# A change to a kernel

A Trainium2 kernel in Tile for eight cores. Each change is traced through the code before it is run; then its result is given, and at the end why.

## The inputs

From the reference program:

~~~python
D_MODEL = 2048
BATCH = 1
SEQ = 256
DEPTH = 2
CHUNK = 64
N_MIXERS = 2
N_A = (DEPTH + N_MIXERS - 1) // N_MIXERS
N_B = DEPTH // N_MIXERS
A_HEADS = 16
A_HEAD_DIM = D_MODEL // A_HEADS
A_LEFT_CHUNKS = 8
A_PAD = A_LEFT_CHUNKS * CHUNK
A_BAND = (A_LEFT_CHUNKS + 1) * CHUNK
A_REL_CLIP = 128
B_HEADS = 8
B_QK_DIM = D_MODEL // (2 * B_HEADS)
B_V_DIM = 2 * B_QK_DIM
Q_BLOCK = 128
T5_BUCKETS = 32
T5_MAX_DIST = 128
D_FF = 4 * D_MODEL
EPS = 1e-6
NEG_INF = -1e30
kernel_name = "hybrid_chunkband_diffattn_sqrelu_trunk"
_drawn_inputs = setup_float32
def setup_float32(seed: int = 0) -> dict:
    key = jax.random.key(0)
    ks = jax.random.split(key, 12)
    f32 = jnp.float32
    x = jax.random.normal(ks[0], (BATCH, SEQ, D_MODEL), f32)
    norm_g = 1.0 + 0.05 * jax.random.normal(ks[1], (DEPTH, 4, D_MODEL), f32)
    a_w_qkv = jax.random.normal(ks[2], (N_A, D_MODEL, 3 * D_MODEL), f32) * D_MODEL ** -0.5
    a_w_o = jax.random.normal(ks[3], (N_A, D_MODEL, D_MODEL), f32) * D_MODEL ** -0.5
    a_rel_bias = 0.5 * jax.random.normal(ks[4], (N_A, 2 * A_REL_CLIP + 1, A_HEADS), f32)
    b_w_qkv = jax.random.normal(ks[5], (N_B, D_MODEL, 3 * D_MODEL), f32) * D_MODEL ** -0.5
    b_w_o = jax.random.normal(ks[6], (N_B, D_MODEL, D_MODEL), f32) * D_MODEL ** -0.5
    b_lambda = 0.1 * jax.random.normal(ks[7], (N_B, 4, B_QK_DIM), f32)
    b_subln_g = 1.0 + 0.05 * jax.random.normal(ks[8], (N_B, B_V_DIM), f32)
    t5_bias = 0.5 * jax.random.normal(ks[9], (T5_BUCKETS, B_HEADS), f32)
    w_up = jax.random.normal(ks[10], (DEPTH, D_MODEL, D_FF), f32) * D_MODEL ** -0.5
    w_down = jax.random.normal(ks[11], (DEPTH, D_FF, D_MODEL), f32) * D_FF ** -0.5
    return {"x": x, "norm_g": norm_g, "a_w_qkv": a_w_qkv, "a_w_o": a_w_o,
            "a_rel_bias": a_rel_bias, "b_w_qkv": b_w_qkv, "b_w_o": b_w_o,
            "b_lambda": b_lambda, "b_subln_g": b_subln_g, "t5_bias": t5_bias,
            "w_up": w_up, "w_down": w_down}
def setup_float32(seed=0):
    import zlib
    import numpy as np
    out = dict(_drawn_inputs(seed))
    spreads = {}
    factors = {}
    for name, (base, spread) in spreads.items():
        noise = np.random.default_rng([zlib.crc32(name.encode()), seed]).standard_normal(out[name].shape)
        drawn = base * np.exp(spread * noise) if base else spread * noise
        out[name] = jnp.asarray(drawn.astype(out[name].dtype))
    for name, factor in factors.items():
        out[name] = (out[name] * factor).astype(out[name].dtype)
    return out
def setup_inputs():
    return {k: jnp.asarray(v).astype(jnp.bfloat16) for k, v in setup_float32(0).items()}
~~~

## The kernel

This version passes the check below.

~~~python
import math
import numpy as np
import concourse.bass as bass
from concourse import mybir
from concourse.masks import make_identity
F32 = mybir.dt.float32
BF = mybir.dt.bfloat16
ALU = mybir.AluOpType
ACT = mybir.ActivationFunctionType
AX = mybir.AxisListType
D = 2048
EPS = 1e-6
NEG = -1e30
GROUPS = [list(range(8))]
ALL = ("core_a", "core_b", "hbm")
T5_RUNS = [(0, 165, 15), (165, 192, 14), (192, 210, 13), (210, 224, 12), (224, 233, 11),
           (233, 240, 10), (240, 244, 9), (244, 248, 8), (248, 249, 7), (249, 250, 6),
           (250, 251, 5), (251, 252, 4), (252, 253, 3), (253, 254, 2), (254, 255, 1),
           (255, 256, 0), (256, 257, 17), (257, 258, 18), (258, 259, 19), (259, 260, 20),
           (260, 261, 21), (261, 262, 22), (262, 263, 23), (263, 267, 24), (267, 271, 25),
           (271, 278, 26), (278, 287, 27), (287, 301, 28), (301, 319, 29), (319, 346, 30),
           (346, 383, 31)]
def input_shard_spec():
    return {
        "a_w_o": (None, ALL, None),
        "b_w_o": (None, ALL, None),
        "a_rel_bias": (None, None, ALL),
        "t5_bias": (None, ALL),
        "w_up": (None, None, ALL),
        "w_down": (None, ALL, None),
    }
def kernel(tc, ins, outs):
    nc = tc.nc
    from contextlib import ExitStack
    with ExitStack() as es:
        _body(tc, nc, ins, outs, es)
def _body(tc, nc, ins, outs, es):
    out = outs[0]
    const = es.enter_context(tc.sbuf_pool(name="const", bufs=1))
    wpool = es.enter_context(tc.sbuf_pool(name="wts", bufs=1))
    work = es.enter_context(tc.sbuf_pool(name="work", bufs=2))
    dram = es.enter_context(tc.tile_pool(name="dram", bufs=1, space=bass.MemoryType.DRAM))
    psb = es.enter_context(tc.psum_pool(name="psb", bufs=4))
    psa = es.enter_context(tc.psum_pool(name="psa", bufs=3))
    psn = es.enter_context(tc.psum_pool(name="psn", bufs=1))
    nc.scalar.preload_act_table_set("natural_log_exp_and_others")
    xs = [work.tile([128, D], BF, tag="po", name=f"x_{h}") for h in range(2)]
    nc.sync.dma_start(out=xs[0][:, 0:1024], in_=ins["x"][0, 0:128, 0:1024])
    g_raw = const.tile([128, 128], BF, name="g_raw")
    nc.scalar.dma_start(out=g_raw[:], in_=ins["norm_g"].rearrange("l i (c p) -> (l i c) p", p=128))
    nc.scalar.dma_start(out=xs[0][:, 1024:2048], in_=ins["x"][0, 0:128, 1024:2048])
    rb = const.tile([1, 257, 2], BF, name="rb")
    nc.scalar.dma_start(out=rb[:], in_=ins["a_rel_bias"][:, :, :])
    pid = nc.sync.partition_id()
    inflight = []
    moved = [0]
    T_LOAD = 11.5
    def wload(dst, src, depth):
        i = nc.sync.dma_start(out=dst, in_=src)
        if len(inflight) >= depth:
            tc.add_manual_dep(i.ins, inflight[-depth].ins.name,
                              mybir.DependencyInfo(mybir.DependencyClass.Sync, mybir.DependencyReason.DATA),
                              reason="pace weight loads")
        inflight.append(i)
        moved[0] += 1
    def avail():
        m = moved[0]
        return T_LOAD + 0.82 * m + 0.1 * max(0, m - 20) + 0.2 * max(0, m - 36) + 0.9
    wq, wv, wo, wu, wd, at = {}, {}, {}, {}, {}, {}
    x16 = []
    def load_attn(layer, depth):
        nm = "a" if layer == 0 else "b"
        src = ins[f"{nm}_w_qkv"][0].rearrange("(c p) (j n) -> p c j n", p=128, j=3)
        wq[layer], wv[layer] = [], []
        for i in range(4):
            t = wpool.tile([128, 4, 2, 256], BF, tag="wq", bufs=8, name=f"wq{layer}_{i}")
            for j in range(2):
                wload(t[:, :, j, :], src[:, 4 * i:4 * i + 4, j, bass.ds(pid * 256, 256)], depth)
            wq[layer].append(t)
            at["q", layer, i] = avail()
            if (layer, i) == (0, 2):
                nc.sync.dma_start(out=xs[1][:], in_=ins["x"][0, 128:256, :])
                moved[0] += 2
        for i in range(4):
            t = wpool.tile([128, 4, 256], BF, tag="wv", bufs=8, name=f"wv{layer}_{i}")
            wload(t[:], src[:, 4 * i:4 * i + 4, 2, bass.ds(pid * 256, 256)], depth)
            wv[layer].append(t)
            at["v", layer, i] = avail()
        for h in range(2 if layer == 0 else 0):
            t = work.tile([128, 256], BF, tag="x16", bufs=2, name=f"x16_{h}")
            nc.sync.dma_start(out=t[:], in_=ins["x"][0, bass.ds(pid * 16 + 128 * h, 16), :].rearrange(
                "t (b f) -> (t b) f", b=8))
            x16.append(t)
        t = wpool.tile([128, 2, D], BF, tag="wo", bufs=2, name=f"wo{layer}")
        for n in range(2):
            for k in range(2):
                wload(t[:, k, n * 1024:(n + 1) * 1024],
                      ins[f"{nm}_w_o"][0, k * 128:(k + 1) * 128, n * 1024:(n + 1) * 1024], depth)
        wo[layer] = t
        at["o", layer] = avail()
    def load_up(layer, i, depth):
        src = ins["w_up"][layer].rearrange("(c p) n -> p c n", p=128)
        t = wpool.tile([128, 16, 256], BF, tag="wm", bufs=8, name=f"wu{layer}_{i}")
        for j in range(4):
            wload(t[:, 4 * j:4 * j + 4, :], src[:, 4 * j:4 * j + 4, i * 256:(i + 1) * 256], depth)
        wu[layer, i] = t
        at["u", layer, i] = avail()
    def load_down(layer, i, depth):
        src = ins["w_down"][layer].rearrange("(k p) n -> p k n", p=128)
        t = wpool.tile([128, 8, 512], BF, tag="wm", bufs=8, name=f"wd{layer}_{i}")
        for j in range(4):
            wload(t[:, 2 * j:2 * j + 2, :], src[:, 2 * j:2 * j + 2, i * 512:(i + 1) * 512], depth)
        wd[layer, i] = t
        at["d", layer, i] = avail()
    load_attn(0, 5)
    idb = const.tile([128, 128], BF, name="idb")
    make_identity(nc, idb[:])
    flip = const.tile([128, 128], BF, name="flip")
    nc.gpsimd.memset(flip[:], 0.0)
    nc.gpsimd.affine_select(out=flip[:], in_=flip[:], compare_op=ALU.not_equal, fill=1.0,
                            base=-127, pattern=[[1, 128]], channel_multiplier=1)
    ones = const.tile([128, 128], BF, name="ones")
    nc.vector.memset(ones[:], 1.0 / D)
    onec = const.tile([128, 1], BF, name="onec")
    nc.vector.memset(onec[:], 1.0 / 256)
    one128 = const.tile([128, 128], F32, name="one128")
    nc.vector.memset(one128[:], 1.0)
    def gb(l, i):
        return gT[:, 4 * l + i, :].unsqueeze(2).broadcast_to([128, 16, 16])
    def bt(r):
        return r[:].unsqueeze(1).broadcast_to([128, 16, 16])
    epsc = const.tile([128, 1], F32, name="epsc")
    nc.vector.memset(epsc[:], EPS)
    def rsqrt(r, st, eps=None):
        nc.scalar.activation(r, st, ACT.Ln, bias=epsc[:] if eps is None else eps)
        nc.scalar.activation(r, r, ACT.Exp, scale=-0.5)
    sel8 = const.tile([128, 8, 128], BF, name="sel8")
    nc.vector.memset(sel8[:], 0.0)
    wz = const.tile([128, 512], BF, name="wz")
    nc.vector.memset(wz[:], 0.0)
    def keep_warm(n):
        for k in range(n):
            pw = psb.tile([128, 512], F32, tag="b", name="pw")
            nc.tensor.matmul(pw[:], lhsT=wz[:, 0:128], rhs=wz[:], start=True, stop=True)
    keep_warm(5)
    gp = psn.tile([128, 128], BF, tag="n", name="gp")
    nc.tensor.transpose(gp[:], g_raw[:], idb[:])
    gT = const.tile([128, 8, 16], F32, name="gT")
    nc.vector.tensor_copy(gT[:].rearrange("p a c -> p (a c)"), gp[:])
    def behind(i, j):
        tc.add_manual_dep(i.ins, j.ins.name,
                          mybir.DependencyInfo(mybir.DependencyClass.NoSync, mybir.DependencyReason.DATA),
                          reason="order")
    order = {}
    def first_norm(h):
        x = xs[h]
        yield (0.0, 0.0, 0, 9.5 + 9.0 * h)
        ya = [work.tile([128, 8, 128], BF, tag="ag", bufs=6, name="y0") for _ in range(2)]
        ss = work.tile([128, 2], F32, tag="ss", name="ss")
        for q in range(4):
            yield (0.26, 0.0, 0, 11.4 + 8.8 * h + 0.6 * (q // 2))
            pt = psb.tile([128, 4, 128], BF, tag="b", name="px")
            for k in range(4):
                c = 4 * q + k
                nc.tensor.transpose(pt[:, k, :], x[:, c * 128:(c + 1) * 128], idb[:])
            s = slice(4 * (q % 2), 4 * (q % 2) + 4)
            if q != 1:
                order["y0", h] = nc.vector.tensor_tensor(
                    out=ya[q // 2][:, s, :], in0=pt[:],
                    in1=gT[:, 0, 4 * q:4 * q + 4].unsqueeze(2).broadcast_to([128, 4, 128]), op=ALU.mult)
            else:
                for k in range(4):
                    i = nc.scalar.activation(ya[0][:, 4 + k, :], pt[:, k, :], ACT.Copy, scale=gT[:, 0, 4 + k:5 + k])
        for j in range(2):
            junk = work.tile([128, 1024], BF, tag="xn", bufs=1, name="junk")
            k = nc.scalar.activation(junk[:], x[:, j * 1024:(j + 1) * 1024], ACT.Square, accum_out=ss[:, j:j + 1])
            if j == 0:
                behind(k, i)
        r = work.tile([128, 1], F32, tag="r0", name="r0")
        nc.vector.tensor_tensor(out=r[:], in0=ss[:, 0:1], in1=ss[:, 1:2], op=ALU.add)
        nc.scalar.activation(r[:], r[:], ACT.Ln, bias=epsc[:], scale=1.0 / D)
        nc.scalar.activation(r[:], r[:], ACT.Exp, scale=-0.5)
        dg = work.tile([128, 128], F32, tag="dg", bufs=1, name="dg")
        nc.vector.tensor_scalar(dg[:], idb[:], r[:], None, op0=ALU.mult)
        R = work.tile([128, 8, 16], F32, tag="R", bufs=4, name="R")
        spawn(5 + h, spread(dg, R, h))
        return (lambda c: ya[c // 8][:, c % 8, :]), R
    def spread(dg, R, h):
        yield (0.3, 0.0, 0, 16.5 + 9.5 * h)
        pr = psn.tile([128, 128], F32, tag="n", name="pr")
        nc.tensor.matmul(pr[:], lhsT=one128[:], rhs=dg[:], start=True, stop=True)
        nc.vector.tensor_copy(R[:].rearrange("p r t -> p (r t)"), pr[:])
    res, msq, U = [None] * 2, [None] * 2, [None] * 2
    def residual(h):
        yield (0.13, 0.0, 2.6, 26.0 + 1.5 * h)
        px = psn.tile([128, 2, 16, 8], BF, tag="n", name="px16")
        for e in range(2):
            nc.tensor.transpose(px[:, e].rearrange("p t b -> p (t b)"), x16[h][:, e * 128:(e + 1) * 128], idb[:])
        t = const.tile([128, 16, 16], F32, name=f"res{h}")
        nc.vector.tensor_copy(t[:].rearrange("p (b e) t -> p e t b", e=2), px[:])
        res[h] = t
        sq = work.tile([128, 16, 16], BF, tag="sq", bufs=1, name="sq")
        nc.vector.tensor_tensor(out=sq[:], in0=t[:], in1=t[:], op=ALU.mult)
        yield (0.42, 1.2, 2.6, 0)
        st = psn.tile([128, 16], F32, tag="n", name="st0")
        for c in range(16):
            nc.tensor.matmul(st[:], lhsT=ones[:], rhs=sq[:, c, :], start=(c == 0), stop=(c == 15))
        m = const.tile([128, 3, 16], F32, name=f"msq{h}")
        nc.vector.tensor_copy(m[:, 2, :], st[:])
        msq[h] = m
        set_u(h, 0, 2)
    def set_u(h, l, i):
        u = const.tile([128, 16, 16], F32, name=f"U{h}_{l}_{i}", tag=f"U{h}")
        nc.gpsimd.tensor_tensor(out=u[:], in0=res[h][:], in1=gb(l, i), op=ALU.mult)
        U[h] = u
    def gather(src, r, h):
        dst = [work.tile([128, 8, 8, 16], BF, tag="ag", bufs=6, name="ag") for _ in range(2)]
        R = work.tile([128, 8, 16], F32, tag="R", bufs=4, name="R")
        with tc.collective(replica_groups=GROUPS, shared_outs=[d[:] for d in dst] + [R[:]], sems=3,
                           stream=f"g{h}") as cc:
            n = [cc.remote_dma_broadcast_einops(
                dst[j][:].rearrange("p r c t -> p r (c t)"), src[j][:].rearrange("p c t -> p (c t)"),
                remote_sem=cc.sems[j], repeat="R p f -> S p R f") for j in range(2)]
            n.append(cc.remote_dma_broadcast_einops(R[:], r[:], remote_sem=cc.sems[2], repeat="R p f -> S p R f"))
            for j, d in enumerate(dst + [R]):
                cc.wait_inc(cc.sems[j], n[j], acquire=[d[:]], expected_ns=2000)
        return (lambda c: dst[c // 8][:, :, c % 8, :]), R
    def exchange(po, h):
        dst = [work.tile([128, 1536], BF, tag="rxa", name="rxa"), work.tile([128, 512], BF, tag="rxb", name="rxb")]
        with tc.collective(replica_groups=GROUPS, shared_outs=[d[:] for d in dst], sems=2, stream=f"a{h}") as cc:
            n = [0, 0]
            for lo, hi in ((0, 1024), (1024, 1536), (1536, 2048)):
                j, off = (1, 1536) if lo == 1536 else (0, 0)
                n[j] += cc.remote_dma_broadcast_einops(
                    dst[j][:, lo - off:hi - off], po[:, lo:hi],
                    remote_sem=cc.sems[j], rearrange="R (S t) f -> S (R t) f")
            for j in range(2):
                cc.wait_inc(cc.sems[j], n[j], acquire=[dst[j][:]], expected_ns=2000)
        return dst
    def add_norm(rx, h, l, gi, nxt, after, lat):
        yst = psn.tile([128, 19, 16], F32, tag="n", name="y")
        y, st = yst[:, 0:16, :], yst[:, 16:19, :]
        yg = work.tile([128, 16, 16], F32, tag="yg", name="yg")
        S = work.tile([128, 3, 16, 16], BF, tag="S", name="S")
        V = work.tile([128, 16, 16], F32, tag="V", name="V")
        for j, (a, b) in enumerate(((0, 12), (12, 16))):
            s = slice(a, b)
            shape = [128, b - a, 16]
            yield (0.028 * (b - a), lat if j == 0 else 1.2, 0, 0)
            for c in range(a, b):
                nc.tensor.matmul(y[:, c, :], lhsT=rx[j][:, (c - a) * 128:(c - a + 1) * 128], rhs=sel[:],
                                 start=True, stop=True)
            sq = nc.scalar.activation(S[:, 0, s, :], y[:, s, :], ACT.Square)
            if j == 1 and (l, h, gi) == (0, 0, 1):
                for e in exps:
                    behind(e, sq)
            nc.vector.tensor_tensor(out=yg[:, s, :], in0=y[:, s, :],
                                    in1=gT[:, 4 * l + gi, s].unsqueeze(2).broadcast_to(shape), op=ALU.mult)
            if nxt:
                nc.vector.scalar_tensor_tensor(out=S[:, 1, s, :], in0=res[h][:, s, :], scalar=2.0, in1=yg[:, s, :],
                                               op0=ALU.mult, op1=ALU.mult)
                if j == 0:
                    nc.scalar.activation(S[:, 2, s, :], yg[:, s, :], ACT.Square)
                else:
                    nc.vector.tensor_tensor(out=S[:, 2, s, :], in0=yg[:, s, :], in1=yg[:, s, :], op=ALU.mult)
                nc.gpsimd.tensor_tensor(out=V[:, s, :], in0=yg[:, s, :],
                                        in1=gT[:, 4 * nxt[0] + nxt[1], s].unsqueeze(2).broadcast_to(shape),
                                        op=ALU.mult)
        yield (0.42, 1.2, 0, 0)
        for c in range(16):
            nc.tensor.matmul(st[:, 0:3, :], lhsT=ones[:], rhs=S[:, :, c, :], start=(c == 0), stop=(c == 15))
        r1 = work.tile([128, 2, 16], F32, tag="r1", name="r1")
        nc.scalar.activation(r1[:, 1, :], st[:, 0, :], ACT.Ln, bias=epsc[:])
        nc.scalar.activation(r1[:, 0, :], r1[:, 1, :], ACT.Exp, scale=-0.5)
        r1b = r1[:, 0, :].unsqueeze(1).broadcast_to([128, 16, 16])
        out_y = None
        if nxt:
            nc.scalar.activation(r1[:, 1, :], r1[:, 1, :], ACT.Exp, scale=-1.0)
            m = msq[h]
            yield (0.0, 0.75, 0, 0)
            i = nc.vector.tensor_tensor(out=V[:], in0=V[:], in1=r1b, op=ALU.mult)
            if (l, h, gi) == (1, 0, 1):
                both["V"] = i
                if "a" in both:
                    behind(i, both["a"])
            nc.vector.tensor_tensor(out=m[:, 0:2, :], in0=st[:, 1:3, :], in1=r1[:], op=ALU.mult)
            q = work.tile([128, 16], F32, tag="q", name="q")
            hg = [work.tile([128, 8, 16], BF, tag="hg", bufs=4, name="hg") for _ in range(2)]
            nc.vector.tensor_tensor(out=hg[0][:], in0=V[:, 0:8, :], in1=U[h][:, 0:8, :], op=ALU.add)
            nc.vector.tensor_reduce(out=q[:], in_=m[:].rearrange("p k t -> p t k"), axis=AX.X, op=ALU.add)
            nc.vector.tensor_tensor(out=hg[1][:], in0=V[:, 8:16, :], in1=U[h][:, 8:16, :], op=ALU.add)
            nc.vector.tensor_scalar(m[:, 2, :], q[:], 0.0, None, op0=ALU.max)
            yield (0.0, 1.2, 0, 0)
            r2 = work.tile([128, 16], F32, tag="r2", name="r2")
            rsqrt(r2[:], m[:, 2, :])
            out_y = gather(hg, r2, h)
        def update():
            nc.gpsimd.tensor_tensor(out=yg[:], in0=yg[:], in1=r1b, op=ALU.mult)
            nc.gpsimd.tensor_tensor(out=res[h][:], in0=res[h][:], in1=yg[:], op=ALU.add)
            if after:
                set_u(h, *after)
        return out_y, update
    use = {}
    def used(kind, l, i):
        use[kind, l, i] = use.get((kind, l, i), 0) + 1
        if l == 0 and use[kind, l, i] == 2:
            (load_up if kind == "u" else load_down)(1, i, 3)
    for i in range(4):
        load_up(0, i, 4)
    for i in range(4):
        load_down(0, i, 4)
    load_attn(1, 3)
    kT = [const.tile([128, 2, 256], BF, name=f"kT{l}") for l in range(2)]
    vv = [const.tile([128, 2, 256], BF, name=f"vv{l}") for l in range(2)]
    def qk(y, l, h, lat, update):
        yT, R = y
        pq = psb.tile([128, 4, 128], F32, tag="b", name="pq")
        for c in range(16):
            if c == 8 and l:
                update()
            yield (0.27, lat if c == 0 else 0.3 if c == 8 and l else 0.0, 3, at["q", l, c // 4] if l == 0 else 0)
            for m in range(4):
                nc.tensor.matmul(pq[:, m, :], lhsT=wq[l][c // 4][:, c % 4, m // 2, (m % 2) * 128:(m % 2 + 1) * 128],
                                 rhs=yT(c), start=(c == 0 and m == 0), stop=(c == 15 and m == 3),
                                 skip_group_check=True)
        qT = work.tile([128, 2, 128], BF, tag="qT", name="qT")
        rt = R[:].rearrange("p r t -> p (r t)")
        for m in range(2):
            nc.vector.scalar_tensor_tensor(out=qT[:, m, :], in0=pq[:, m, :], scalar=128 ** -0.5, in1=rt,
                                           op0=ALU.mult, op1=ALU.mult)
            nc.vector.tensor_tensor(out=kT[l][:, m, h * 128:(h + 1) * 128], in0=pq[:, 2 + m, :], in1=rt, op=ALU.mult)
        spawn(7 + 2 * l + h, values(y, l, h))
        return qT
    def values(y, l, h):
        yT, R = y
        pv = psb.tile([128, 2, 128], F32, tag="b", name="pv")
        for c in range(16):
            if c % 2 == 0:
                yield (0.27, 0.0, 2.5, at["v", l, c // 4] if l == 0 else 0)
            for m in range(2):
                nc.tensor.matmul(pv[:, m, :], lhsT=wv[l][c // 4][:, c % 4, m * 128:(m + 1) * 128],
                                 rhs=yT(c), start=(c == 0 and m == 0), stop=(c == 15 and m == 1),
                                 skip_group_check=True)
        vT = work.tile([128, 2, 128], BF, tag="vT", name="vT")
        nc.vector.tensor_tensor(out=vT[:], in0=pv[:],
                                in1=R[:].rearrange("p r t -> p (r t)").unsqueeze(1).broadcast_to([128, 2, 128]),
                                op=ALU.mult)
        yield (0.13, 1.0, 1, 0)
        pt = psa.tile([128, 256], BF, tag="a", name="vt")
        for m in range(2):
            nc.tensor.transpose(pt[:, m * 128:(m + 1) * 128], vT[:, m, :], idb[:])
        nc.scalar.activation(vv[l][:, h, :], pt[:], ACT.Copy)
        if (l, h) == (1, 1):
            keep_warm(2)
    exps = [None] * 2
    def softmax(qT, l, h):
        nk = 128 * (h + 1)
        nm = work.tile([128, 2], F32, tag="nm", name="nm")
        p = work.tile([128, 2, 256], BF, tag="p", name="p")
        sm = work.tile([128, 2], F32, tag="sm", name="sm")
        ri = work.tile([128, 2], F32, tag="ri", name="ri")
        for m in range(2):
            yield (0.15 + 0.1 * h, 0.95 if m == 0 else 0.25, 1, 0)
            ps = psa.tile([128, 256], F32, tag="a", name="ps")
            mm = [(flip[:], tb[:, m if l == 0 else 2, 256 - nk:]), (qT[:, m, :], kT[l][:, m, :nk])]
            for i, (a, b) in enumerate(mm[::-1] if (l, h) == (0, 0) else mm):
                nc.tensor.matmul(ps[:, :nk], lhsT=a, rhs=b, start=(i == 0), stop=(i == 1))
            nc.vector.tensor_reduce(out=nm[:, m:m + 1], in_=ps[:, :nk], axis=AX.X, op=ALU.max, negate=True)
            exps[m] = nc.scalar.activation(p[:, m, :nk], ps[:, :nk], ACT.Exp, bias=nm[:, m:m + 1], accum_out=sm[:, m:m + 1])
        if l:
            return p, sm, ri, nk
        for m in range(2):
            yield (0.0, 0.45 + 0.2 * h, 1, 0)
            nc.vector.reciprocal(ri[:, m:m + 1], sm[:, m:m + 1])
            nc.vector.tensor_scalar(p[:, m, :nk], p[:, m, :nk], ri[:, m:m + 1], None, op0=ALU.mult)
        return p, ri, nk
    def attn_a(qT, l, h):
        p, ri, nk = yield from softmax(qT, l, h)
        pT = work.tile([128, 2, 2, 128], BF, tag="pT", name="pT")
        for m in range(2):
            yield (0.07 * (h + 1), 0.15 if m == 0 else 0.4, 1, 0)
            pt = psa.tile([128, 2, 128], BF, tag="a", name="pt")
            for k in range(h + 1):
                nc.tensor.transpose(pt[:, k, :], p[:, m, k * 128:(k + 1) * 128], idb[:])
            if m == 0:
                nc.vector.tensor_copy(pT[:, m, :h + 1, :], pt[:, :h + 1, :])
            else:
                nc.scalar.activation(pT[:, m, :h + 1, :], pt[:, :h + 1, :], ACT.Copy)
        po = psa.tile([128, 2, 128], F32, tag="a", name="po")
        oT = work.tile([128, 2, 128], BF, tag="oT", name="oT")
        yield (0.14 * (h + 1), 0.7, 1, 0, 7 + h)
        for m in range(2):
            for k in range(h + 1):
                nc.tensor.matmul(po[:, m, :], lhsT=vv[l][:, k, m * 128:(m + 1) * 128], rhs=pT[:, m, k, :],
                                 start=(k == 0), stop=(k == h))
        nc.scalar.activation(oT[:], po[:], ACT.Copy)
        return oT, None
    LAT_A = (0.9, 0.95)
    both = {}
    def attn_b(qT, l, h):
        p, sm, ri, nk = yield from softmax(qT, l, h)
        yield (0.0, LAT_A[0] + 0.4 * h, 1, 0)
        c1, es0 = ri[:, 1:2], ri[:, 0:1]
        nc.vector.reciprocal(c1, sm[:, 1:2])
        nc.vector.scalar_tensor_tensor(out=c1, in0=c1, scalar=sm[:, 0:1], in1=lamn[:], op0=ALU.mult, op1=ALU.mult)
        a = work.tile([128, 256], BF, tag="pa", name="a")
        if h == 1:
            both["a"] = i = nc.vector.scalar_tensor_tensor(out=a[:, :nk], in0=p[:, 1, :nk], scalar=c1, in1=p[:, 0, :nk],
                                                           op0=ALU.mult, op1=ALU.add)
            if "V" in both:
                behind(both["V"], i)
        else:
            nc.vector.scalar_tensor_tensor(out=a[:, :nk], in0=p[:, 1, :nk], scalar=c1, in1=p[:, 0, :nk],
                                           op0=ALU.mult, op1=ALU.add)
        nc.vector.scalar_tensor_tensor(out=es0, in0=sm[:, 0:1], scalar=EPS, in1=sm[:, 0:1], op0=ALU.mult, op1=ALU.mult)
        yield (0.07 * (h + 1), LAT_A[1], 1, 0)
        pt = psa.tile([128, 2, 128], BF, tag="a", name="pt")
        for k in range(h + 1):
            nc.tensor.transpose(pt[:, k, :], a[:, k * 128:(k + 1) * 128], idb[:])
        pT = work.tile([128, 2, 128], BF, tag="pT", name="pT")
        nc.vector.tensor_copy(pT[:, :h + 1, :], pt[:, :h + 1, :])
        yield (0.14 * (h + 1), 0.75, 1, 0, 9 + h)
        oT = work.tile([128, 2, 128], BF, tag="oT", name="oT")
        sq = work.tile([128, 2, 128], BF, tag="osq", name="osq")
        for e in range(2):
            po = psa.tile([128, 128], F32, tag="a", name="po")
            for k in range(h + 1):
                nc.tensor.matmul(po[:], lhsT=vv[l][:, k, e * 128:(e + 1) * 128], rhs=pT[:, k, :],
                                 start=(k == 0), stop=(k == h))
            if e == 0:
                nc.vector.tensor_scalar(oT[:, 0, :], po[:], sg[:, 0:1], None, op0=ALU.mult)
                nc.scalar.activation(sq[:, 0, :], po[:], ACT.Square)
            else:
                nc.scalar.activation(oT[:, 1, :], po[:], ACT.Copy, scale=sg[:, 1:2])
                nc.scalar.activation(sq[:, 1, :], po[:], ACT.Square)
        def scale():
            st = psa.tile([128, 1], F32, tag="a", name="ost")
            for e in range(2):
                nc.tensor.matmul(st[:], lhsT=sq[:, e, :], rhs=onec[:], start=(e == 0), stop=(e == 1))
            r = work.tile([128, 1], F32, tag="or", name="or")
            rsqrt(r[:], st[:], es0)
            return r
        return oT, scale
    def rows_out(lhs, w, nk, scale, l, h, lat, prio, nb):
        po = work.tile([128, D], BF, tag="po", name="po_s")
        for n, (lo, hi) in enumerate(((0, 512), (512, 1024), (1024, 1536), (1536, 1792), (1792, 2048))):
            pp = psb.tile([128, hi - lo], F32, tag="b", name="pp")
            nt = lo // 512
            for k in range(nk):
                if k % 2 == 0:
                    yield (0.53 * (hi - lo) / 512, lat if (n, k) == (0, 0) else 0.55 if (n, nk, l, h) == (2, 2, 1, 0) else 0.0,
                           prio, nb(nt))
                nc.tensor.matmul(pp[:], lhsT=lhs(k), rhs=w(k, nt)[:, lo - nt * 512:hi - nt * 512],
                                 start=(k == 0), stop=(k == nk - 1))
            if n == 0 and scale is not None:
                scale = scale()
            if nk == 8 and n != 3:
                used("d", l, nt)
            if n % 2 == 1:
                nc.scalar.activation(po[:, lo:hi], pp[:], ACT.Copy, scale=1.0 if scale is None else scale[:])
            elif scale is None:
                nc.vector.tensor_copy(po[:, lo:hi], pp[:])
            else:
                nc.vector.tensor_scalar(po[:, lo:hi], pp[:], scale[:], None, op0=ALU.mult)
        return exchange(po, h)
    LAT_AG = 2.35
    def up(y, l, h, update):
        yT, R = y
        hT = work.tile([128, 8, 128], BF, tag="hT", name="hT")
        for b in range(4):
            pu = psb.tile([128, 2, 128], F32, tag="b", name="pu")
            for m in range(2):
                for c in range(16):
                    if c % 8 == 0:
                        if (b, m) == (1, 0) and c == 0:
                            update()
                            if l == 1:
                                spawn(11 + h, res_rows(h))
                        yield (0.53, LAT_AG if (b, m, c) == (0, 0, 0) else 0.25 if (b, m, c) == (0, 0, 8) else 0.0, 3, at["u", l, b] if l == 0 else 0)
                    nc.tensor.matmul(pu[:, m, :], lhsT=wu[l, b][:, c, m * 128:(m + 1) * 128],
                                     rhs=yT(c), start=(c == 0), stop=(c == 15))
            used("u", l, b)
            t = work.tile([128, 2, 128], F32, tag="relu", name="relu")
            nc.vector.scalar_tensor_tensor(
                out=t[:], in0=pu[:], scalar=0.0,
                in1=R[:].rearrange("p r t -> p (r t)").unsqueeze(1).broadcast_to([128, 2, 128]),
                op0=ALU.max, op1=ALU.mult)
            nc.scalar.activation(hT[:, 2 * b:2 * b + 2, :], t[:], ACT.Square)
        return hT
    same = const.tile([128, 128], F32, name="same")
    idf = const.tile([128, 128], F32, name="idf")
    g_rows = const.tile([128, 256], BF, name="g_rows")
    def rows_tables():
        yield (0.0, 0.0, 2.6, 93.5)
        flat = sel8[:].rearrange("p b j -> p (b j)")
        nc.vector.tensor_copy(bass.AP(flat.tensor, flat.offset, [list(flat.ap[0]), [129, 8], [8, 16]]),
                              sel[:].unsqueeze(1).broadcast_to([128, 8, 16]))
        nc.vector.tensor_copy(idf[:], idb[:])
        w = const.tile([128, 16], F32, name="same_w")
        nc.vector.tensor_reduce(out=w[:], in_=idb[:].rearrange("p (t b) -> p t b", b=8), axis=AX.X, op=ALU.add)
        nc.vector.tensor_scalar(same[:].rearrange("p (t b) -> p t b", b=8), w[:].unsqueeze(2).broadcast_to([128, 16, 8]),
                                1.0 / D, None, op0=ALU.mult)
        gx = work.tile([128, 2, 16, 8], BF, tag="sq", bufs=1, name="gx")
        nc.vector.tensor_copy(gx[:], gT[:, 7, :].rearrange("p (b e) -> p e b", e=2).unsqueeze(2).broadcast_to(
            [128, 2, 16, 8]))
        yield (0.14, 1.0, 2.6, 0)
        pg = psb.tile([128, 2, 128], BF, tag="b", name="pg")
        for e in range(2):
            nc.tensor.transpose(pg[:, e, :], gx[:, e].rearrange("p t b -> p (t b)"), idb[:])
        nc.vector.tensor_copy(g_rows[:], pg[:].rearrange("p e f -> p (e f)"))
    def res_rows(h):
        rx = work.tile([128, 2, 16, 8], F32, tag="yg", name="resx")
        nc.vector.tensor_copy(rx[:], res[h][:].rearrange("p (b e) t -> p e t b", e=2))
        yield (0.5, 0.6, 2.6, 0)
        pr = psb.tile([128, 2, 128], F32, tag="b", name="prr")
        for e in range(2):
            nc.tensor.transpose(pr[:, e, :], rx[:, e].rearrange("p t b -> p (t b)"), idf[:])
        t = work.tile([128, 256], F32, tag="V", name="res_rows")
        nc.vector.tensor_copy(t[:], pr[:].rearrange("p e f -> p (e f)"))
        res_rows_t[h] = t
    res_rows_t = [None] * 2
    def finish(rx, h, lat):
        y = psn.tile([128, 260], F32, tag="n", name="yf")
        for j, (a, b) in enumerate(((0, 6), (6, 8))):
            yield (0.14 * (b - a), lat if j == 0 else 2.1 - lat / 3, 0, 0)
            for k in range(a, b):
                nc.tensor.matmul(y[:, 0:256], lhsT=sel8[:, k, :], rhs=rx[j][:, (k - a) * 256:(k - a + 1) * 256],
                                 start=(k == 0), stop=(k == 7))
        ss = work.tile([128, 1], F32, tag="ss1", name="ss1")
        junk = work.tile([128, 256], BF, tag="sq", bufs=1, name="junk1")
        nc.scalar.activation(junk[:], y[:, 0:256], ACT.Square, accum_out=ss[:])
        yg = work.tile([128, 256], F32, tag="yg", name="ygf")
        nc.vector.tensor_tensor(out=yg[:], in0=y[:, 0:256], in1=g_rows[:], op=ALU.mult)
        yield (0.1, 1.5 if h == 0 else 0.7, 0, 0)
        nc.tensor.matmul(y[:, 256:257], lhsT=same[:], rhs=ss[:], start=True, stop=True)
        r = work.tile([128, 1], F32, tag="or", name="rf")
        rsqrt(r[:], y[:, 256:257])
        fin = work.tile([128, 256], BF, tag="fin", name="fin")
        nc.vector.scalar_tensor_tensor(out=fin[:], in0=yg[:], scalar=r[:], in1=res_rows_t[h][:], op0=ALU.mult, op1=ALU.add)
        o = work.tile([128, 8, 256], BF, tag="po", name="o")
        parts = [slice(0, 128)] if h == 0 else [slice(0, 64), slice(64, 128)]
        dst = out[0, h * 128:(h + 1) * 128, :].rearrange("(R t) (b f) -> (t b) R f", R=8, b=8)
        with tc.collective(replica_groups=GROUPS, shared_outs=[o[p] for p in parts], sems=len(parts), stream=f"g{h}") as cc:
            n = [cc.remote_dma_broadcast_einops(o[p], fin[p], remote_sem=cc.sems[i], repeat="R p f -> S p R f")
                 for i, p in enumerate(parts)]
            for i, p in enumerate(parts):
                cc.wait_inc(cc.sems[i], n[i], acquire=[o[p]], expected_ns=2000)
        for i, p in enumerate(parts):
            (nc.scalar if i else nc.sync).dma_start(out=dst[p], in_=o[p])
    def half(h):
        yT = yield from first_norm(h)
        update = None
        for l in range(2):
            qT = yield from qk(yT, l, h, LAT_AG if l else 0.8, update)
            oT, r = yield from (attn_a if l == 0 else attn_b)(qT, l, h)
            rx = yield from rows_out(lambda k: oT[:, k, :], lambda k, n: wo[l][:, k, n * 512:(n + 1) * 512],
                                     2, r, l, h, 0.66, 2, lambda n: at["o", l] if l == 0 else 0)
            yT, update = yield from add_norm(rx, h, l, 1, (l, 2), (1, 0) if l == 0 else None, 2.8 + 2 * h - 0.2 * l * h)
            hT = yield from up(yT, l, h, update)
            rx = yield from rows_out(lambda k: hT[:, k, :], lambda k, n: wd[l, n][:, k, :],
                                     8, None, l, h, 0.0, 3, lambda n: at["d", l, n] if l == 0 else 0)
            if l == 0:
                yT, update = yield from add_norm(rx, h, l, 3, (1, 0), (1, 2), 1.1 + h / 2)
        yield from finish(rx, h, 0.6)
    NE = 384
    hot_np = np.zeros((32, NE), np.float32)
    for a, b, k in T5_RUNS:
        hot_np[k, a:b] = 1.0
    hot_d = nc.inline_tensor(hot_np, name="t5_hot")
    hot = const.tile([32, NE], BF, name="hot")
    nc.gpsimd.dma_start(hot[:], hot_d[:])
    t5 = const.tile([32, 1], BF, name="t5")
    nc.gpsimd.dma_start(out=t5[:], in_=ins["t5_bias"][:, :])
    lam_init = 0.8 - 0.6 * math.exp(-0.3)
    lm = const.tile([1, 4, 128], BF, name="lm")
    nc.gpsimd.dma_start(out=lm[:], in_=ins["b_lambda"][0:1, :, :])
    sg_raw = const.tile([2, 128], BF, name="sg_raw")
    nc.gpsimd.dma_start(out=sg_raw[:], in_=ins["b_subln_g"].rearrange("o (e p) -> (o e) p", p=128))
    ea = work.tile([1, 3, NE], BF, tag="rxa", name="ea")
    nc.vector.memset(ea[:], 0.0)
    def toeplitz(a, b):
        for i in range(a, b):
            e = ea[:, i, :]
            nc.gpsimd.dma_start(out=tb[:, i, :], in_=bass.AP(e.tensor, e.offset, [list(e.ap[0]), [1, 128], [1, 256]]))
        nc.gpsimd.memset(tb[64:128, a:b, 192:256], NEG)
    sel = const.tile([128, 16], BF, name="sel")
    tb = const.tile([128, 3, 256], BF, name="tb")
    lamn = const.tile([128, 1], F32, name="lamn")
    sg = const.tile([128, 2], F32, name="sg")
    def tables():
        yield (0.0, 0, 1, 14.0)
        behind(nc.vector.tensor_copy(ea[:, 0:2, 0:128], rb[:, 0:1, :].rearrange("o j i -> o i j").broadcast_to([1, 2, 128])),
               order["y0", 0])
        nc.vector.tensor_copy(ea[:, 0:2, 128:383], rb[:, 1:256, :].rearrange("o j i -> o i j"))
        toeplitz(0, 2)
        yield (0.3, 0, 1, 17.0)
        pe = psa.tile([1, NE], F32, tag="a", name="pe")
        nc.tensor.matmul(pe[:], lhsT=t5[:], rhs=hot[:], start=True, stop=True)
        nc.vector.tensor_copy(ea[:, 2, :], pe[:])
        toeplitz(2, 3)
        yield (0.0, 0, 1, 27.0)
        selw = const.tile([128, 16], F32, name="selw")
        behind(nc.vector.tensor_reduce(out=selw[:], in_=idb[:].rearrange("p (r t) -> p t r", r=8), axis=AX.X,
                                       op=ALU.add), order["y0", 1])
        nc.vector.tensor_copy(sel[:], selw[:])
        yield (0.0, 0, 1, 58.0)
        lp = const.tile([1, 2, 128], F32, name="lp")
        behind(nc.vector.tensor_tensor(out=lp[:], in0=lm[:, 0::2, :], in1=lm[:, 1::2, :], op=ALU.mult), order["y0", 1])
        ls = const.tile([1, 2], F32, name="ls")
        nc.vector.tensor_reduce(out=ls[:], in_=lp[:], axis=AX.X, op=ALU.add)
        le = const.tile([1, 2], F32, name="le")
        nc.scalar.activation(le[:], ls[:], ACT.Exp)
        lneg = const.tile([1, 1], F32, name="lneg")
        nc.vector.scalar_tensor_tensor(out=lneg[:], in0=le[:, 1:2], scalar=-lam_init, in1=le[:, 0:1],
                                       op0=ALU.add, op1=ALU.subtract)
        yield (0.2, 1.5, 1, 0)
        plam = psa.tile([128, 1], F32, tag="a", name="plam")
        nc.tensor.matmul(plam[:], lhsT=one128[0:1, :], rhs=lneg[:], start=True, stop=True)
        nc.vector.tensor_copy(lamn[:], plam[:])
        yield (0.1, 0, 1, 0)
        psg = psa.tile([128, 2], BF, tag="a", name="psg")
        nc.tensor.transpose(psg[:], sg_raw[:], idb[:2, :2])
        nc.vector.tensor_scalar(sg[:], psg[:], 1.0 - lam_init, None, op0=ALU.mult)
    with tc.manual_schedule(engines={mybir.EngineType.PE}):
        now = 9.5
        live = {0: half(0), 1: half(1), 2: residual(0), 3: residual(1), 4: tables(), 13: rows_tables()}
        head, stage = {}, dict.fromkeys(live, 0)
        def advance(g):
            try:
                cost, lat, prio, nb, *dep = next(live[g])
                stage[g] += g in head and prio != head[g][2]
                head[g] = (max(now + lat, nb), cost, prio, dep)
            except StopIteration:
                del live[g]
        def spawn(g, gen):
            live[g] = gen
            stage[g] = 0
            advance(g)
        for g in list(live):
            advance(g)
        while live:
            free = [g for g in live if not any(d in live for d in head[g][3])]
            wait = min(head[g][0] for g in free) - now
            if wait > 0.5 and now > 30:
                keep_warm(min(8, int(wait * 1.8)))
            now = max(now, now + wait)
            g = min((g for g in free if head[g][0] <= now), key=lambda g: (head[g][2], stage[g], g))
            now += head[g][1]
            advance(g)
~~~

## The check

Each version is built for the chip and then run in the instruction-level simulator with its race detector on. The run must end, and the outputs must be finite and agree with the reference within bounds. A version can fail by a data race, a semaphore race, a deadlock, NaN or inf, wrong values, a read of memory that it has not written, or a refusal by the build. The simulator fills memory that was never written with NaN and refuses most reads of bytes that still belong to an earlier tile. Tile gives a tile its slot at its first write; tiles of one tag take their slots in the order in which the code first writes them, while other ready work may be reordered; a deadlock over slots is found when the kernel is built.

## Change 1, to the kernel above

~~~diff
--- before.py
+++ after.py
@@ -158,7 +158,7 @@
         ya = [work.tile([128, 8, 128], BF, tag="ag", bufs=6, name="y0") for _ in range(2)]
         ss = work.tile([128, 2], F32, tag="ss", name="ss")
         for q in range(4):
-            yield (0.26, 0.0, 0, 11.4 + 8.8 * h + 0.6 * (q // 2))
+            yield (0.26, 0.0, 0, 11.4 + 8.8 * h + (0.6 + h) * (q // 2))
             pt = psb.tile([128, 4, 128], BF, tag="b", name="px")
             for k in range(4):
                 c = 4 * q + k
~~~

### Trace

1. The diff has one hunk, in `first_norm`. The not-before time of the four transpose steps becomes `11.4 + 8.8*h + (0.6 + h)*(q // 2)`. For h=0 nothing changes. For h=1, q=0,1 stay at 20.2 and q=2,3 move from 20.8 to 21.8. No shape, index, tag or semaphore is edited; what moves is the PE order and the order in which the generators trace their code (`px` in tag "b", and everything after it).

2. Does anything depend on that trace order? `order["y0", 1]` is read by `tables()` at 27.0, and q=3 of h=1 is traced near 22.3, so the name is set. A second place is `add_norm`: `if j == 1 and (l, h, gi) == (0, 0, 1): for e in exps: behind(e, sq)`. `behind(i, j)` places i after j, as the pacing call in `wload` does. `exps` is one shared list, overwritten by each `softmax`. It must hold half 1's Exps at that moment, because half 0's Exps feed this `sq`. The schedule therefore has to be run by hand.

3. Common start. `at["q",0,i]` = 14.04, 15.68, 17.32, 20.6; `at["v",0,i]` = 21.42, 22.24, 23.06, 23.88; `at["o",0]` = 27.16. Half 0's qk finishes c=11 at 18.44 and c=12 waits for 20.6. Half 1's q0 and q1 run 20.2 to 20.72.

4. Before the change: c12 ends 20.99, q2 and q3 end 21.51, c15 ends 22.32. Half 0's softmax heads at 23.27, its `po` ends 27.51, and its `rows_out` (ready 28.17) runs 28.33 to 30.45. `add_norm` j=0 heads at 33.25. Half 1's qk c15 ends 33.03, so its softmax heads at 33.98. j=0 runs 33.30 to 33.64, and j=1 heads at 34.84. Softmax m=0 ends 34.43 and m=1 ends 34.95; only then does j=1 go. `exps` holds half 1's pair: sound, by a narrow margin.

5. After the change: q2 is not ready at 20.72, so c12 to c15 of half 0 run straight to 21.80. Half 0's softmax heads at 22.75. q2, q3 and the values steps c0 and c2 fill the time to 22.86, in whichever order the tie at 21.80 resolves. Softmax m=0 ends 23.01, m=1 23.43. Values end 24.78. Half 1's qk gets c0 to c3 by 26.00. The `vt` step ends 26.13, `spread(1)` 26.43, `po` 26.57. `rows_out` of half 0 heads at 27.23.

6. Continuing: residual(0)'s first step ends 26.70, qk c5 27.24. `rows_out` at prio 2 takes 27.24 to 29.36. `add_norm` j=0 heads at 32.16. The residuals and half 1's c6 to c10 reach 31.26, residual(1) ends 31.68, c12 ends 32.22. j=0 runs to 32.56; j=1 heads at 33.76.

7. Half 1's c13 to c15 end 33.37, so its softmax heads at 34.32. Values c0 and c2 end 33.91. At 33.91 j=1 (prio 0, head 33.76) is ready and softmax(1) is not. So j=1 is traced first, 0.4 before half 1's softmax can start.

8. What is in `exps` then? Half 0's two Exps, from 23.01 and 23.43; not None, so no Python error. `behind(e, sq)` puts them after `sq`. But `sq` reads `y`, which reads `rx` from `exchange(po)`, which needs `oT`, `pT`, `p`, and `p` is written by exactly those Exps. The edges close a cycle: Exp(0) → p → pT → oT → po_s → rx → y → sq → Exp(0). Both ends are on ScalarE, whose queue the Trainium skill (TensorE page) calls strict FIFO, so no issue order satisfies it.

9. Remaining places. Tag "n" has one slot and `yst` is held over yields; residual(1) ends 31.68, before 32.16, so no clash arises there. Tag "b": with `pq` of half 0 finished before q2, pressure falls. Tag "ag" still first-writes four y0 tiles before any gather. Tag "R" keeps its order.

10. Finding: the cycle of step 8 is fixed by the traced order, with about 0.4 of margin and no dependence on run-time timing. It precedes any run, so a deadlock found while scheduling is the forecast.

Verdict before the run: it deadlocks (chance of passing: 4 in 100).

### Result

The version deadlocked.

~~~text
concourse.bass_interp.DeadlockException: Deadlock detected!
Tile wu1_0_1153 (needed by I-1154, InstDMACopy from kernel.py::59) is waiting for a slot of tag 'wm' of pool 'wts' (bufs=8); all of that tag's slots are held by wd0_0_211, wd0_1_216, wd0_2_221, wd0_3_226, wu0_0_191, wu0_1_196, wu0_2_201, wu0_3_206.
If the tiles on a line above must be live at the same time, raise bufs= for their tag or give some of them another tag.
Core 0, ins I-462, InstActivation from kernel.py::369 deadlocked waiting for instruction I-714, InstActivation from kernel.py::253 to start in instruction I-462
Core 0, ins I-471, InstActivation from kernel.py::369 deadlocked waiting for instruction I-714, InstActivation from kernel.py::253 to start in instruction I-471
Core 0, ins I-480, InstReciprocal from kernel.py::374 deadlocked waiting for instruction I-462, InstActivation from kernel.py::369 to complete in instruction I-480
Core 0, ins I-481, InstTensorScalarPtr from kernel.py::375 deadlocked waiting for instruction I-462, InstActivation from kernel.py::369 to complete in instruction I-481
Core 0, ins I-481, InstTensorScalarPtr from kernel.py::375 deadlocked waiting for instruction I-480, InstReciprocal from kernel.py::374 to complete in instruction I-481
Core 0, ins I-490, InstReciprocal from kernel.py::374 deadlocked waiting for instruction I-471, InstActivation from kernel.py::369 to complete in instruction I-490
Core 0, ins I-491, InstTensorScalarPtr from kernel.py::375 deadlocked waiting for instruction I-490, InstReciprocal from kernel.py::374 to complete in instruction I-491
Core 0, ins I-491, InstTensorScalarPtr from kernel.py::375 deadlocked waiting for instruction I-471, InstActivation from kernel.py::369 to complete in instruction I-491
Core 0, ins I-500, InstMatmult from kernel.py::384 deadlocked waiting for instruction I-481, InstTensorScalarPtr from kernel.py::375 to complete in instruction I-500
Core 0, ins I-501, InstTensorCopy from kernel.py::386 dead
~~~

## Trying a fix

Step 8 of the trace found this fault. The Exps I-462 and I-471 (line 369), half 0's own pair, wait for I-714, the `sq` of line 253, to start, while `sq` needs their results. The wait of `wu1_0_1153` for a `wm` slot is likely downstream; the message is cut at I-501.

~~~diff
--- before.py
+++ after.py
@@ -253,6 +253,8 @@
             sq = nc.scalar.activation(S[:, 0, s, :], y[:, s, :], ACT.Square)
             if j == 1 and (l, h, gi) == (0, 0, 1):
-                for e in exps:
-                    behind(e, sq)
+                order["sq"] = sq
+                for m in range(2):
+                    if (0, 1, m) in exps:
+                        behind(exps[0, 1, m], sq)
             nc.vector.tensor_tensor(out=yg[:, s, :], in0=y[:, s, :],
                                     in1=gT[:, 4 * l + gi, s].unsqueeze(2).broadcast_to(shape), op=ALU.mult)
@@ -353,5 +355,5 @@
         if (l, h) == (1, 1):
             keep_warm(2)
-    exps = [None] * 2
+    exps = {}
     def softmax(qT, l, h):
         nk = 128 * (h + 1)
@@ -367,5 +369,7 @@
                 nc.tensor.matmul(ps[:, :nk], lhsT=a, rhs=b, start=(i == 0), stop=(i == 1))
             nc.vector.tensor_reduce(out=nm[:, m:m + 1], in_=ps[:, :nk], axis=AX.X, op=ALU.max, negate=True)
-            exps[m] = nc.scalar.activation(p[:, m, :nk], ps[:, :nk], ACT.Exp, bias=nm[:, m:m + 1], accum_out=sm[:, m:m + 1])
+            exps[l, h, m] = nc.scalar.activation(p[:, m, :nk], ps[:, :nk], ACT.Exp, bias=nm[:, m:m + 1], accum_out=sm[:, m:m + 1])
+            if (l, h) == (0, 1) and "sq" in order:
+                behind(exps[l, h, m], order["sq"])
         if l:
             return p, sm, ri, nk
@@ -478,4 +482,6 @@
                                 spawn(11 + h, res_rows(h))
                         yield (0.53, LAT_AG if (b, m, c) == (0, 0, 0) else 0.25 if (b, m, c) == (0, 0, 8) else 0.0, 3, at["u", l, b] if l == 0 else 0)
+                        if l == 1:
+                            both.pop("V", None)
                     nc.tensor.matmul(pu[:, m, :], lhsT=wu[l, b][:, c, m * 128:(m + 1) * 128],
                                      rhs=yT(c), start=(c == 0), stop=(c == 15))
~~~

Keyed by layer and half, `exps` can hand `sq` only half 1's Exps; when those are traced later, `softmax` adds the same edge to the earlier `sq`, which does not depend on them. The guard in `up` drops a late `V` edge once matmuls that need `V` are traced. The moved PE order remains; the main risk is a clash it brings later over the single `n` slot, held across yields by `yst` and `finish`. A pass is more likely. Chance of passing: 82 in 100.

The patched version passed the check.

The run confirms the repair as a whole, though not on a chip. It cures the fault and keeps the moved start of q2 and q3: half 0's Exps are never tied to `sq`, and half 1's still follow it. No run tested the guard in `up` alone, so the `V` hazard it addresses is not proven. The reverse order remains open: `add_norm` still ties Exps already traced, even if transposes that need them were traced before its matmuls.

## Why change 1 failed

The deciding rule comes from the code: `behind` places its first argument after its second, and `exps` named only the last pair traced, whichever half that was. Before the change the order protected these lines: half 1's m=1 softmax step was traced at 34.95, before half 0's j=1 step was taken, so the shared list held the pair that was meant.

On a chip. The build stops while the instructions are being ordered, so no program exists and nothing reaches a chip.

The trace in hindsight. The forecast was right. Steps 7 and 8 decided it. Recounted from the `yield` tuples, the times in steps 3 to 7 hold, including the 34.95 of the old order, with one exception. Step 5 has two steps in the wrong order: at 26.00 `spread(1)` is ready too (`16.5 + 9.5 * h` is 26.0) and has priority 0, so it runs first and ends at 26.30, and `vt` ends at 26.43. Half 0's `po` waits for both and still ends at 26.57, so nothing later moves. Step 8 shortens the chain: the `reciprocal` and `tensor_scalar` between the Exps and the transposes are left out. The tie at 21.80 did not matter, since either order reaches 22.86. The failing build did not test the tag checks in step 9; the patched version, which keeps the moved start time, passed with no clash over slots.

To carry over. When a change moves a start time in a hand-written schedule whose generators share mutable state, replay the order up to each manual dependency and check which instruction the shared name holds at that moment. An edge that places an instruction after something computed from its own result is a deadlock.
